# A change to a kernel

A Trainium2 kernel in raw Bass. Each change is traced through the code before it is run; then its result is given, and at the end why.

## The inputs

From the reference program:

~~~python
D_MODEL = 1024
BATCH = 1
SEQ = 256
DEPTH = 2
HEAD_DIM = 64
MIX_WIDTH = D_MODEL
GROUP_WIDTH = MIX_WIDTH // 2
N_HEADS = GROUP_WIDTH // HEAD_DIM
CONV_WIDTH = 31
MOBA_BLOCK = 256
MOBA_TOPK = 3
MOBA_Q_CHUNK = 32
NSA_KV_HEADS = 2
NSA_KV_WIDTH = NSA_KV_HEADS * HEAD_DIM
NSA_CMP_LEN = 32
NSA_CMP_STRIDE = 16
NSA_CMP_HIDDEN = 256
NSA_SEL_BLOCK = 64
NSA_TOPN = 16
NSA_WINDOW = 512
NSA_Q_CHUNK = 64
NSA_FORCE = 1e4
SWA_KV_HEADS = 2
SWA_KV_WIDTH = SWA_KV_HEADS * HEAD_DIM
SWA_WINDOW = 128
BAND_Q_BLOCK = 128
EPS = 1e-6
NEG = -1e30
TINY = 1e-30
EVEN_SIZES = (GROUP_WIDTH, GROUP_WIDTH, GROUP_WIDTH, GROUP_WIDTH, GROUP_WIDTH, GROUP_WIDTH, GROUP_WIDTH)
ODD_SIZES = (GROUP_WIDTH, NSA_KV_WIDTH, NSA_KV_WIDTH, NSA_KV_WIDTH, NSA_KV_WIDTH, NSA_KV_WIDTH,
             NSA_KV_WIDTH, 3 * N_HEADS, GROUP_WIDTH, GROUP_WIDTH, SWA_KV_WIDTH, SWA_KV_WIDTH, GROUP_WIDTH)
EVEN_IN = sum(EVEN_SIZES)
ODD_IN = sum(ODD_SIZES)
CHUNK = 64
MIX_WIDTH_2 = D_MODEL
D_FF = 2816
def setup_inputs(seed=0):
    out = dict(first_inputs(seed))
    for name, value in second_inputs(seed + 1).items():
        if name != "x":
            out[name + "_2"] = value
    return out
def setup_inputs(seed=0):
    import zlib
    import numpy as np
    out = dict(_drawn_inputs(seed))
    spreads = {}
    factors = {'norm_g': 2.797,
     'a_conv_b': 2.84,
     'a_ln_g': 5.279,
     'a_ln_b': 6.472,
     'b_qnorm_g': 8.0,
     'b_knorm_g': 8.0,
     'c_qnorm_g': 8.0,
     'c_knorm_cmp_g': 43.163,
     'c_knorm_slc_g': 8.0,
     'c_knorm_win_g': 8.0,
     'c_pos_k': 8.0,
     'c_pos_v': 43.056,
     'c_k_b1': 8.0,
     'c_k_b2': 35.782,
     'c_v_b1': 42.148,
     'c_v_b2': 25.993,
     'd_qnorm_g': 8.0,
     'd_knorm_g': 8.0,
     'd_sinks': 47.624,
     'a0_2': 20.44,
     'k_k_2': 200.0,
     'ln_x_b_2': 200.0,
     'ffn1_norm_2': 7.391,
     'mix_norm_2': 2.989,
     'w_lora_up_2': 8.0,
     'a_lora_up_2': 4.396,
     'k_a_2': 8.0,
     'r_k_2': 3.867,
     'ln_x_w_2': 45.834,
     'ffn2_norm_2': 7.537}
    for name, (base, spread) in spreads.items():
        noise = np.random.default_rng([zlib.crc32(name.encode()), seed]).standard_normal(out[name].shape)
        drawn = base * np.exp(spread * noise) if base else spread * noise
        out[name] = jnp.asarray(drawn.astype(out[name].dtype))
    for name, factor in factors.items():
        out[name] = (out[name] * factor).astype(out[name].dtype)
    return out
~~~

## The kernel

This version passes the check below. Parts that the changes do not touch are left out, as marked.

~~~python
from contextlib import ExitStack
import numpy as np
import concourse.bass as bass
from concourse import mybir
ALU = mybir.AluOpType
ACT = mybir.ActivationFunctionType
F32 = mybir.dt.float32
F32R = mybir.dt.float32r
AX_X = mybir.AxisListType.X
P = 128
T = 256
D = 1024
KT = D // P
NTT = T // P
DFF = 2816
FT = DFF // P
HD = 64
NH = 8
# ... lines 19 to 21 left out
CH = 64
# ... lines 23 to 25 left out
RING = 3 * SS
# ... lines 27 to 31 left out
INV_STEPS = 5
class Columns:
    def __init__(self):
        self.at, self.n = {}, 0
    def add(self, name, width):
        self.at[name] = (self.n, width)
        self.n += width
PAR = Columns()
for _name, _w in [("g%d" % i, KT) for i in range(8)] + [
        ("conv_w", 4 * CONV), ("conv_b", 4), ("a_ln_g", 4), ("a_ln_b", 4), ("b_q", 1), ("b_k", 1),
        ("c_q", 1), ("c_cmp", 1), ("c_slc", 1), ("c_win", 1), ("d_q", 1), ("d_k", 1),
        ("pos_k", 16), ("pos_v", 16), ("k_b1", 2), ("v_b1", 2), ("k_b2", 1), ("k_w2", 128), ("v_w2", 128)]:
    PAR.add(_name, _w)
for _l in range(2):
    for _name, _w in [("mu", 14), ("w0", 4), ("a0", 4), ("k_k", 4), ("k_a", 4), ("r_k", 4), ("ln_w", 4),
                      ("ln_b", 4)]:
# ... lines 48 to 55 stand in the diff
def constants():
    c = np.zeros((P, CST.n), np.float32)
    def put(name, a):
        o, w = CST.at[name]
        c[:, o:o + w] = np.asarray(a, np.float64).reshape(P, w)
    i, j = np.arange(P)[:, None], np.arange(P)[None, :]
    same = lambda s: (i // s) == (j // s)
    put("ident", i == j)
    put("ones", np.ones((P, P)))
    put("blk", same(HD))
    put("BD", same(HD))
    put("swap", (i // HD == j // HD) & ((i % HD + HD // 2) % HD == j % HD))
# ... lines 68 to 80 stand in the diff
    cos, sin = np.cos(ang).T, np.sin(ang).T
    cosf = np.concatenate([cos, cos, cos, cos], 0)
    sinf = np.concatenate([-sin, sin, -sin, sin], 0)
    put("cosq", cosf), put("sinq", sinf), put("cosk", cosf * 0.125), put("sink", sinf * 0.125)
    lg = np.log(1.0 - np.power(2.0, -5.0 - np.arange(4, dtype=np.float64)))
    dm = np.zeros((P, 2, 2, P))
    for e in range(2):
        for jj in range(2):
            dm[:, e, jj, :] = np.where(same(CH), np.exp(lg[2 * jj + e] * np.abs(i - j)), 0.0)
    put("DM", dm)
    tok = np.arange(T) % CH
# ... lines 92 to 135 left out
    return np.take(a, idx, axis=axis)
# ... lines 137 to 141 left out
    one = lambda a: cols_tile(a, slice(0, P))
# ... lines 143 to 182 left out
def parameters(x):
    p = np.zeros((P, PAR.n), np.float32)
    def put(name, a):
        o, w = PAR.at[name]
        p[:, o:o + w] = a.reshape(P, w)
    col = lambda v: v.reshape(-1, P).T
# ... lines 189 to 214 left out
    K = lambda t, tt: (t, 4, tt)
# ... lines 216 to 223 left out
def split_plan(kind):
    last = {}
    for n, (first, tiles, _) in enumerate(jobs_of(kind)):
# ... lines 227 to 231 left out
SPLIT = {kind: split_plan(kind) for kind in ("even", "odd", "mix")}
# ... lines 233 to 261 left out
def build(nc, x_in, stream, params, csts, bias_in, lora_in, final_g, vb2, sinks, out):
    ctx = ExitStack()
    with ctx:
        def sb(name, *shape):
            return ctx.enter_context(nc.sbuf_tensor(name, [P, *shape], F32))
        def flat(ap):
            return ap.rearrange("p a b -> p (a b)")
        names = {}
        def sem(name):
            if name not in names:
                names[name] = ctx.enter_context(nc.semaphore(name))
            return names[name]
        PS = ctx.enter_context(nc.psum_tensor("PS", [P, 8, 512], F32))
# ... lines 275 to 287 left out
        def cst(name, lo=0, n=None):
            o, w = CST.at[name]
            return CSTt[:, o + lo:o + (w if n is None else lo + n)]
        ident = cst("ident")
# ... lines 292 to 299 left out
        PROJ_END = 2 * (RING * D + KT * T)
        SPLIT_END = PROJ_END + 2 * SS * T
        place = [0]
        def at(*shape):
            n = int(np.prod(shape))
            o = place[0]
            place[0] = o + n
            assert o + n <= ARENA, o + n
            a = arena[:, o:o + n]
            if len(shape) == 1:
                return a
            letters = "abcdef"[:len(shape)]
            return a.rearrange(f"p ({' '.join(letters)}) -> p {' '.join(letters)}",
                               **{c: s for c, s in zip(letters, shape)})
# ... lines 314 to 321 left out
        place[0] = PROJ_END
        ZA = at(4, T)
# ... lines 324 to 333 left out
        ZB = at(4, T)
# ... lines 335 to 346 left out
        shared_end = place[0]
# ... lines 348 to 350 left out
        place[0] = shared_end
        Q2 = at(4, T)
        KSW = at(2, T)
        KD = at(T)
        X2 = at(2, 2, T)
        R = at(2, 16, 2, NCMP)
        place[0] = 0
# ... lines 358 to 366 stand in the diff
        STm = at(2, 2, 2, P)
# ... lines 368 to 374 stand in the diff
        shifted = at(2, T)
        chunk_end = at(4, NCH)
        wg = at(2, T)
        twd = at(T)
        sgd = at(T)
        kS, rS, vS = at(4, T), at(4, T), at(4, T)
        sw = at(4, T)
        aS = at(4, T)
        gS = at(4, T)
        kkr = at(4, T)
        csum = at(4, T)
        em = at(4, T)
        en = at(4, T)
        ep = at(4, T)
        qR, kR = at(2, T), at(2, T)
        Vret = at(NTT, 512)
# ... lines 391 to 402 stand in the diff
        RpT = rS
        Yl = kh
        FG = arena[:, SPLIT_END + KT * T:SPLIT_END + KT * T + D]
        def bc(ap, n):
            return ap.unsqueeze(2).broadcast_to([ap.shape[0], ap.shape[1], n])
        def rep(ap, n):
# ... lines 409 to 414 stand in the diff
            def __init__(self, eng, name):
                self.eng, self.sem, self.n = eng, sem(name), 0
            def __call__(self, ins):
                ins.then_inc(self.sem, 1)
# ... lines 419 to 426 left out
        def _(sp):
# ... lines 428 to 464 left out
            sp.wait_ge(sem("out_stored"), 16 * NTT)
# ... lines 466 to 470 left out
        def _(pool):
# ... lines 472 to 475 left out
            pool.wait_ge(sem("x_loaded"), 16 * NTT)
            pool.wait_ge(sem(f"w_loaded{NS - 1}"), 16)
            pool.dma_start(CSTt[:, CST_HEAD:], csts[:, CST_HEAD:]).then_inc(sem("const_loaded"), 16)
            pool.dma_start(FULL_BIAS.rearrange("p a b -> p (a b)"), bias_in[:, 0:NH * SPAN]).then_inc(sem("const_loaded"), 16)
            pool.dma_start(SINK, sinks.broadcast_to([P, NH])).then_inc(sem("const_loaded"), 16)
            pool.dma_start(VB2, vb2.broadcast_to([P, HD])).then_inc(sem("const_loaded"), 16)
# ... lines 482 to 494 left out
            pool.dma_start(FG, final_g.broadcast_to([P, D])).then_inc(sem("gain_loaded"), 16)
        @block.tensor
        def _(pe):
# ... lines 498 to 562 left out
            def attention(kind, qs, ks, cmp_step):
                units = attention_units(kind)
                u0, p0, n = UNIT0[kind], PAIR0[kind], len(units)
                for s in range(n + 3):
                    if s < n:
                        qn, j, e, kn, v, m, h, gate, pair, first, last = units[s]
                        rows = slice(e * HD, (e + 1) * HD)
# ... lines 570 to 586 left out
                    if 0 <= s - 3 < n:
                        v_ = s - 3
                        qn, j, e, kn, vc, m, h, gate, pair, first, last = units[v_]
# ... lines 590 to 722 left out
            def ffn(tr0, f0, n):
                def gate_up(i):
                    s = i % SS
                    for part in range(2):
                        if i == 0:
                            pe.wait_ge(sem("gu_lo"), 2 * f0 + part + 1)
# ... lines 729 to 771 left out
            def mixer(l, tr0, jb0, n):
# ... lines 773 to 802 left out
                pe.matmul(PS[:, 1, :], cst("swap"), flat(qR[:]), start=True, stop=True).then_inc(sem("rot_made"), 1)
                pe.matmul(PS[:, 2, :], cst("swap"), flat(kR[:]), start=True, stop=True).then_inc(sem("rot_made"), 1)
                pe.wait_ge(sem("g_copied"), l + 1)
                pe.wait_ge(sem("tilde_made"), l + 1)
                for i, src in enumerate((em, csum, en, vS)):
                    b = 4 + 2 * (i % 2)
                    if i >= 2:
                        pe.wait_ge(sem("tok_copied"), 4 * l + i - 1)
                    for c2 in range(NTT):
                        for j in range(4):
                            ins = pe.transpose(PS[:, b + c2, j * P:(j + 1) * P],
# ... lines 814 to 827 stand in the diff
                                           kW[:, j, c2 * P:(c2 + 1) * P], ident)
                ins.then_inc(sem("kw_made"), 1)
                pe.wait_ge(sem("kw_copied"), l + 1)
                pe.wait_ge(sem("st_masked"), 2 * l + 2)
                for c in range(3):
                    c2, q = c // 2, c % 2
                    b = (2, 3, 0)[c]
                    rows = slice(q * CH, (q + 1) * CH)
# ... lines 836 to 843 left out
                for e in range(2):
                    rows = slice(e * HD, (e + 1) * HD)
# ... lines 846 to 862 left out
                for j in range(2):
                    ins = pe.matmul(PS[:, 4 + j, :], cst("blk"), flat(sw[:, 2 * j:2 * j + 2, :]), start=True, stop=True)
# ... lines 865 to 867 left out
                prods = ((csum, em), (em, csum), (en, em), (csum, ep), (en, ep))
                for g in range(2):
                    cc = slice(g * P, (g + 1) * P)
                    for i, (lhs, rhs) in enumerate(prods):
                        m = 5 * g + i
                        b = 4 + 2 * (m % 2)
                        if m == 1:
# ... lines 875 to 964 stand in the diff
                    for c in range(1, 4):
                        ins = pe.matmul(PS[:, 2 + j // 2, (j % 2) * T + c * CH:(j % 2) * T + (c + 1) * CH],
                                        Sst3[:, c - 1, j, :], RpT[:, j, c * CH:(c + 1) * CH], start=True, stop=True)
                ins.then_inc(sem("ys_made"), 1)
                pe.wait_ge(sem("y_sum_made"), l + 1)
                for j in range(2):
                    ins = pe.matmul(PS[:, 4 + j, :], cst("blk"), flat(Yl[:, 2 * j:2 * j + 2, :]), start=True, stop=True)
# ... lines 972 to 993 left out
        def _(act):
# ... lines 995 to 997 left out
            def rstd(n):
                act.preload_act_table_set("natural_log_exp_and_others")
                for t in range(NTT):
                    if n:
                        act.wait_ge(sem("x_made"), 4 * (n - 1) + 2 * t + 2)
                    elif t == 0:
                        act.wait_ge(sem("x_loaded"), 16 * NTT)
# ... lines 1005 to 1010 left out
            def hT_split(n):
                for i in range(4):
                    act.wait_ge(sem("hT_made"), 4 * n + i + 1)
                    half, cols = slice(4 * (i % 2), 4 * (i % 2) + 4), slice((i // 2) * P, (i // 2 + 1) * P)
                    act.activation(Hh[:, half, cols], HTt[:, half, cols], ACT.Copy).then_inc(sem("hT_hi"), 1)
            now = {}
            def split_to(count):
                tiles, last, _ = SPLIT[now["kind"]]
                for q in range(now["done"], count):
                    tile = 3 * now["tr0"] + tiles[q]
                    act.wait_ge(sem(f"w_loaded{tile // 3 % NS}"), 16 * (tile // 3 // NS + 1))
                    if q >= RING:
                        act.wait_ge(sem("job_made"), now["jb0"] + last[tiles[q - RING]] + 1)
                    act.activation(Wh[:, q % RING], Wr[:, tile % (3 * NS)], ACT.Copy).then_inc(sem("tile_hi"), 1)
# ... lines 1025 to 1040 left out
            def square_and_copy(jb0, hn0, n, i, dst, width=512):
                ps = job_made(jb0, n)
                act.activation(sq[:, i, 0:width], ps[:, 0:width], ACT.Square).then_inc(sem("sq_made"), 1)
                act.activation(dst, ps[:, 0:width], ACT.Copy).then_inc(sem("job_out"), 1)
            def inv_root(dst, src, scale, bias=None, out_scale=None):
                done.wait(done(act.activation(dst, src, ACT.Ln, scale=scale, bias=cst("eps") if bias is None else bias)))
# ... lines 1047 to 1074 left out
            def even_layer(jb0, hn0):
# ... lines 1076 to 1081 left out
                for n in range(4, 8):
                    dst = Q1 if n < 6 else K1
                    j = 2 * (n % 2)
                    square_and_copy(jb0, hn0, n, n - 4, flat(dst[:, j:j + 2, :]))
                for n in range(8, 10):
                    act.activation(V[:, n - 8, :], job_made(jb0, n), ACT.Copy).then_inc(sem("job_out"), 1)
                act.preload_act_table_set("natural_log_exp_and_others")
                headnorms("even", hn0, range(4))
                for n in range(10, 14):
                    dst = ZB if n < 12 else ZA
                    j = 2 * (n % 2)
                    act.activation(flat(dst[:, j:j + 2, :]), job_made(jb0, n), ACT.Silu).then_inc(sem("job_out"), 1)
# ... lines 1094 to 1104 left out
            def odd_layer(jb0, hn0):
# ... lines 1106 to 1128 left out
                for n in range(6, 10):
                    dst = Q1 if n < 8 else Q2
# ... lines 1131 to 1136 left out
                for n in range(10, 14):
                    dst = ZA if n < 12 else ZB
                    j = 2 * (n % 2)
                    act.activation(flat(dst[:, j:j + 2, :]), job_made(jb0, n), ACT.Silu).then_inc(sem("job_out"), 1)
# ... lines 1141 to 1144 left out
                def hook(s):
                    if s == 2:
                        act.wait_ge(sem("pct_made"), 1)
                        act.activation(flat(PcT), PS[:, 2, :], ACT.Copy).then_inc(sem("pct_copied"), 1)
# ... lines 1149 to 1169 left out
            def ffn(tr0, f0):
# ... lines 1171 to 1173 left out
                def step(i, it=None):
# ... lines 1175 to 1178 left out
                    act.activation(Ah[:, s, :], aT[:, s, :], ACT.Copy).then_inc(sem("act_hi"), 1)
# ... lines 1180 to 1191 left out
            def mixer(l, jb0):
                act.wait_ge(sem("const_loaded"), CONSTS)
                def raw_copy(n):
# ... lines 1195 to 1197 left out
                    act.activation(raw[:, n % 2, :, 1:T + 1], ps, ACT.Copy).then_inc(sem("job_out"), 1)
# ... lines 1199 to 1218 left out
                act.activation(flat(gS), banks(4), ACT.Copy).then_inc(sem("g_copied"), 1)
                act.wait_ge(sem("kkr_made"), l + 1)
                act.activation(flat(kksq), flat(kkr), ACT.Square).then_inc(sem("kksq_made"), 1)
# ... lines 1222 to 1228 left out
                act.activation(flat(en), flat(csum), ACT.Exp, scale=KAPPA).then_inc(sem("decay_exp"), 1)
                act.wait_ge(sem("kkss_bounded"), l + 1)
                done.wait(done(act.activation(flat(sw), flat(sw), ACT.Ln, scale=KK_SCALE)))
                act.activation(flat(sw), flat(sw), ACT.Exp, scale=-0.5, bias=cst("kkb")).then_inc(sem("kkrs_made"), 1)
                for n, dst in ((7, qR), (8, kR)):
                    act.activation(flat(dst), job_made(jb0, n), ACT.Copy).then_inc(sem("job_out"), 1)
                for n in (9, 10):
                    act.activation(Vret[:, n - 9, :], job_made(jb0, n), ACT.Copy).then_inc(sem("job_out"), 1)
# ... lines 1237 to 1240 left out
                for i, dst in enumerate((None, Btok, Ktok, Vtok)):
                    act.wait_ge(sem("tok_made"), 4 * l + i + 1)
                    b = 4 + 2 * (i % 2)
                    for c2 in range(NTT):
# ... lines 1245 to 1247 left out
                        else:
                            ins = act.activation(dst[:, c2, :], PS[:, b + c2, :], ACT.Copy)
                    ins.then_inc(sem("tok_copied"), 1)
                act.wait_ge(sem("kw_made"), l + 1)
                act.activation(flat(Kwtok), PS[:, 1, :], ACT.Copy).then_inc(sem("kw_copied"), 1)
                act.preload_act_table_set("natural_log_exp_and_others")
                for e in range(2):
                    act.wait_ge(sem("oret_made"), 2 * l + e + 1)
                    act.activation(flat(Osq[:, 2 * e:2 * e + 2, :]), PS[:, e, :], ACT.Square)
                    ins = act.activation(flat(Oret[:, 2 * e:2 * e + 2, :]), PS[:, e, :], ACT.Copy)
                ins.then_inc(sem("osq_made"), 1)
                act.wait_ge(sem("oss_made"), l + 1)
# ... lines 1260 to 1280 stand in the diff
                inv_root(flat(aS), banks(6), 1.0 / HD, cst("lneps")).then_inc(sem("gn_rs_made"), 1)
            for n, (kind, l, tr0, jb0, f0, hn0) in enumerate(PHASES):
                rstd(n)
                if kind.startswith("ffn"):
# ... lines 1285 to 1298 left out
        def _(dve):
# ... lines 1300 to 1302 left out
            def normed(n, gain):
# ... lines 1304 to 1307 left out
                def part(i):
                    return slice(4 * (i % 2), 4 * (i % 2) + 4), slice((i // 2) * P, (i // 2 + 1) * P)
                def gained(i):
                    half, cols = part(i)
# ... lines 1312 to 1314 left out
                def low(i):
                    half, cols = part(i)
# ... lines 1317 to 1326 left out
            def split_to(count):
                tiles, last, _ = SPLIT[now["kind"]]
# ... lines 1329 to 1343 left out
            def add_to_x(n, factor):
                for t in range(NTT):
                    for half in range(2):
                        dve.wait_ge(sem("acc_made"), 4 * n + 2 * t + half + 1)
                        cols = slice(half * 512, (half + 1) * 512)
                        dve.scalar_tensor_tensor(X[:, t, cols], PS[:, 2 * t + half, :], factor, X[:, t, cols],
                                                 ALU.mult, ALU.add).then_inc(sem("x_made"), 1)
# ... lines 1351 to 1358 left out
            def attention(kind, z_of, hook):
                units = attention_units(kind)
                u0, p0, n = UNIT0[kind], PAIR0[kind], len(units)
                for s in range(n + 5):
                    if s < n:
# ... lines 1364 to 1370 left out
                        dve.scalar_tensor_tensor(S[:, r, :], PS[:, 4 + s % 2, 0:SPAN], HD ** -0.5,
                                                 (FULL_BIAS, WIN_BIAS)[m][:, h, :],
                                                 ALU.mult, ALU.add).then_inc(sem("s_biased"), 1)
# ... lines 1374 to 1381 left out
                    if 0 <= s - 1 < n:
# ... lines 1383 to 1386 left out
                        if m:
                            done.wait(done(dve.tensor_tensor(den[:, r, :], den[:, r, :], sexp[:, r, :], ALU.add)))
# ... lines 1389 to 1404 left out
            def even_layer(jb0, hn0):
# ... lines 1406 to 1410 left out
                for c in range(4):
                    dve.tensor_scalar(conv[:, c, :], hpad[:, c, 0:T], par("conv_w", c, 1), par("conv_b", c, 1),
                                      ALU.mult, ALU.add).then_inc(sem("conv_step"), 1)
# ... lines 1414 to 1441 left out
            def odd_layer(jb0, hn0):
# ... lines 1443 to 1463 left out
                for j in range(4):
                    rows = slice(32 * j, 32 * j + 32)
# ... lines 1466 to 1492 left out
                mask = cst("cmp_mask").rearrange("p (t n) -> p t n", t=2)
# ... lines 1494 to 1508 left out
            def split_gu(tr0, f0, i, it=None, parts=(0, 1)):
                for part in parts:
                    dve.wait_ge(sem("gu_hi"), turns(it, 2 * FLOOP, 2 * (f0 + i) + part + 1))
# ... lines 1512 to 1543 left out
            def mixer(l, jb0):
# ... lines 1545 to 1569 left out
                dve.tensor_tensor(flat(em), flat(csum), flat(sw), ALU.subtract).then_inc(sem("csum_made"), 1)
# ... lines 1571 to 1577 left out
                dve.tensor_scalar(flat(sw), banks(6), 1e-24, None, ALU.max).then_inc(sem("kkss_bounded"), 1)
# ... lines 1579 to 1582 left out
                done.wait(done(dve.scalar_tensor_tensor(flat(kh), flat(kh), 1.0, flat(kS), ALU.add, ALU.mult)))
                split_for(8)
                dve.wait_ge(sem("kkrs_made"), l + 1)
                done.wait(done(dve.tensor_tensor(flat(kkr), flat(kkr), flat(sw), ALU.mult)))
# ... lines 1587 to 1592 left out
                done.wait(done(dve.tensor_tensor(flat(csum), flat(kkr), flat(aS), ALU.mult)))
# ... lines 1594 to 1597 left out
                done.wait(done(dve.tensor_copy(chunk_end, ep.rearrange("p j (c t) -> p j c t", c=NCH)[:, :, :, CH - 1])))
                dve.tensor_tensor(flat(ep), flat(ep), flat(rS), ALU.mult).then_inc(sem("tilde_made"), 1)
                for n in range(10, 13):
                    split_for(n)
                for i, (a, c_, s_) in enumerate(((qR, "cosq", "sinq"), (kR, "cosk", "sink"))):
# ... lines 1603 to 1607 left out
                    done.wait(done(dve.tensor_tensor(a, a, tR, ALU.add)))
                dve.tensor_tensor(flat(qW), flat(qR), cst("QW"), ALU.mult)
                dve.tensor_tensor(flat(kW), flat(kR), cst("KW"), ALU.mult).then_inc(sem("ret_qk_made"), 1)
                dm = cst("DM").rearrange("p (e j n) -> p e j n", e=2, j=2)
                for e in range(2):
                    dve.wait_ge(sem("st_made"), 2 * l + e + 1)
# ... lines 1614 to 1635 left out
                dve.wait_ge(sem("tok_made"), 4 * l + 4)
                dve.tensor_tensor(flat(vS), banks(4), flat(vS), ALU.mult).then_inc(sem("bonus_made"), 1)
                dsts = (("XI", "M2"), (Lab, "SL"), (LakT, "SU"), (LrbT, "IU"), (LrkT, "IU"))
                for g in range(2):
# ... lines 1640 to 1660 stand in the diff
                dve.wait_ge(sem("state_sum"), 3 * l + 1)
                dve.tensor_tensor(Sst3[:, 0], PS[:, 6, :].rearrange("p (j n) -> p j n", j=4), EM, ALU.mult)\
                   .then_inc(sem("state_made"), 1)
                dve.wait_ge(sem("m_made"), 2 * l + 2)
                mt = Mt.rearrange("p c j n -> p (c j) n")
                done.wait(done(dve.tensor_tensor(mt, bank2(0, P), rep(cst("BD"), 8), ALU.mult)))
                dve.tensor_tensor(mt, mt, rep(ident, 8), ALU.add).then_inc(sem("m_masked"), 1)
                dve.wait_ge(sem("state_made"), 3 * l + 1)
                done.wait(done(dve.tensor_tensor(EM, rep(cst("BD"), 4), bc(chunk_end[:, :, 1], P), ALU.mult)))
# ... lines 1670 to 1680 stand in the diff
                        done.wait(done(dve.tensor_tensor(EM, rep(cst("BD"), 4), bc(chunk_end[:, :, 2], P), ALU.mult)))
                dve.wait_ge(sem("yl_copied"), 2 * l + 2)
                dve.wait_ge(sem("ys_made"), l + 1)
                for jj in range(2):
                    ys = PS[:, 2 + jj, :].rearrange("p (j t) -> p j t", j=2)[:, :, CH:T]
                    yl = Yl[:, 2 * jj:2 * jj + 2, CH:T]
                    ins = dve.tensor_tensor(yl, yl, ys, ALU.add)
                ins.then_inc(sem("y_sum_made"), 1)
                dve.wait_ge(sem("gn_sum"), 2 * l + 1)
                dve.scalar_tensor_tensor(flat(Yl), banks(4), -1.0 / HD, flat(Yl), ALU.mult, ALU.add)\
                   .then_inc(sem("y_centred"), 1)
                dve.wait_ge(sem("gn_rs_made"), l + 1)
                done.wait(done(dve.tensor_tensor(flat(Yl), flat(Yl), flat(aS), ALU.mult)))
# ... lines 1694 to 1697 left out
                done.wait(done(dve.tensor_tensor(flat(Yl), flat(Yl), flat(vS), ALU.add)))
                dve.tensor_tensor(flat(YT[:, 0:4, :]), flat(Yl), flat(gS), ALU.mult).then_inc(sem("y_mix_made"), 1)
# ... lines 1700 to 1730 left out
~~~

## The check

Each version is built for the chip and then run in the instruction-level simulator with its race detector on. The run must end, and the outputs must be finite and agree with the reference within bounds. A version can fail by a data race, a semaphore race, a deadlock, NaN or inf, wrong values, a read of memory that it has not written, or a refusal by the build. The simulator fills memory that was never written with NaN and refuses most reads of bytes that still belong to an earlier tile.

## Change 1, to the kernel above

~~~diff
--- before.py
+++ after.py
@@ -48,8 +48,8 @@
         PAR.add(f"{_name}{_l}", _w)
 CST = Columns()
 for _name, _w in [("ident", P), ("ones", P), ("blk", P), ("swap", P), ("eps", 1), ("lneps", 1), ("kkb", 1),
-                  ("SU", P), ("IU", P), ("SL", P), ("M2", P)] + [(f"M{4 << i}", P) for i in range(INV_STEPS)] + [
-        ("BD", P), ("cosq", T), ("sinq", T), ("cosk", T), ("sink", T), ("DM", 4 * P), ("QW", 2 * T), ("KW", 2 * T),
+                  ("SU", P), ("IU", P), ("SL", P), ("M2", P)] + [(f"M{4 << i}", CH // 2) for i in range(INV_STEPS)] + [
+        ("I64", CH), ("BD", P), ("cosq", T), ("sinq", T), ("cosk", T), ("sink", T), ("DM", 4 * P), ("QW", 2 * T), ("KW", 2 * T),
         ("g64", 2), ("scan", T), ("cmp_bias", 16 * NCMP), ("cmp_mask", 2 * NCMP)]:
     CST.add(_name, _w)
 CST_HEAD = CST.at["SU"][0]
@@ -68,13 +68,16 @@
     put("eps", np.full((P, 1), EPS))
     put("lneps", np.full((P, 1), LNX_EPS))
     put("kkb", np.full((P, 1), 0.5 * np.log(KK_SCALE)))
-    put("SU", same(CH) & (j > i))
-    put("IU", same(CH) & (j >= i))
-    put("SL", same(CH) & (j < i))
-    put("M2", same(2) & (j > i))
+    row, col = i % CH, j % CH
+    put("SU", col > row)
+    put("IU", col >= row)
+    put("SL", col < row)
+    put("M2", (row // 2 == col // 2) & (col > row))
+    put("I64", (row == col)[:, :CH])
     for k in range(INV_STEPS):
         s = 2 << k
-        put(f"M{2 * s}", same(2 * s) & ~same(s) & (j > i))
+        n = np.arange(CH // 2)[None, :]
+        put(f"M{2 * s}", (row // (2 * s) == n // s) & (row % (2 * s) < s))
     half = HD // 2
     inv = (1.0 / np.power(np.float32(10000.0), np.linspace(0.0, 1.0, half, dtype=np.float32))).astype(np.float32)
     ang = (np.arange(T, dtype=np.float32)[:, None] * inv[None, :]).astype(np.float32)
@@ -358,9 +361,9 @@
         AW = at(NTT, NH, 2, HD)
         Btok, Ktok, Vtok = at(NTT, 512), at(NTT, 512), at(NTT, 512)
         matrices = place[0]
-        Lab, LakT, LrbT, LrkT = ([at(NH, P) for _ in range(2)] for _ in range(4))
+        Lab, LakT, LrbT, LrkT = (at(2, NH, CH) for _ in range(4))
         assert place[0] <= PROJ_END
-        place[0] = matrices
+        place[0] = matrices + 4 * 2 * NH * CH
         qW, kW = at(2, T), at(2, T)
         tR = at(2, T)
         Kwtok = at(NTT, 256)
@@ -368,7 +371,7 @@
         RS = at(3, 2, P)
         Oret = at(4, T)
         ret_rs = at(4 * T)
-        assert place[0] <= matrices + 8 * NH * P
+        assert place[0] <= PROJ_END
         place[0] = PROJ_END
         kh = at(4, T)
         raw = at(2, 2, T + 1)
@@ -391,12 +394,17 @@
         gret = at(4, T)
         kksq = YT[:, 0:4, :]
         Osq = YT[:, 4:8, :]
-        as_matrices = lambda a: a.rearrange("p a b -> p (a b)").rearrange("p (m n) -> p m n", n=P)
-        XI = [as_matrices(kkr), as_matrices(kS)]
-        YI = [as_matrices(em), as_matrices(csum)]
-        GI = [as_matrices(en), as_matrices(aS)]
-        AU = [flat(a).rearrange("p (a n) -> p a n", a=2) for a in YI]
-        Mt = GI[0].rearrange("p (c j) n -> p c j n", c=2)
+        XI = flat(kkr).rearrange("p (g m n) -> p g m n", g=2, n=CH)
+        YI = flat(kS).rearrange("p (g s n) -> p g s n", g=2, n=P)
+        GI = flat(aS)[:, 0:2 * NH * CH // 2].rearrange("p (g m n) -> p g m n", g=2, n=CH // 2)
+        def place_of(j, e):
+            return 4 * (j % 2) + 2 * e + j // 2
+        def half(q):
+            return slice(q * CH, (q + 1) * CH)
+        def later_columns(a, s):
+            return a.rearrange("p m (b two i) -> p m b two i", two=2, i=s)[:, :, :, 1, :]
+        AU = [flat(a).rearrange("p (a n) -> p a n", a=2) for a in (em, csum)]
+        Mt = flat(en).rearrange("p (c j n) -> p c j n", c=2, n=P)
         aw = AW.rearrange("p a b c d -> p (a b c d)")
         Sst3 = aw[:, 0:3 * 4 * P].rearrange("p (c j n) -> p c j n", c=3, j=4)
         EM = aw[:, 3 * 4 * P:4 * 4 * P].rearrange("p (j n) -> p j n", j=4)
@@ -409,6 +417,8 @@
             return ap.unsqueeze(1).broadcast_to([ap.shape[0], n, ap.shape[1]])
         def banks(a, n=2):
             return PS[:, a:a + n, :].rearrange("p a b -> p (a b)")
+        def chunks_of(a, g):
+            return banks(a).rearrange("p (q m t) -> p m q t", q=2, t=CH)[:, 4 * g:4 * g + 4]
         def bank2(a, w):
             return banks(a).rearrange("p (a b) -> p a b", b=w)
         class Steps:
@@ -814,14 +824,15 @@
                                                src[:, j, c2 * P:(c2 + 1) * P], ident)
                     ins.then_inc(sem("tok_made"), 1)
                 pe.wait_ge(sem("ret_qk_made"), l + 1)
-                for e in range(2):
-                    rows = slice(e * HD, (e + 1) * HD)
-                    for j in range(2):
-                        for c2 in range(NTT):
-                            cc = slice(c2 * P, (c2 + 1) * P)
+                for j in range(2):
+                    for c2 in range(NTT):
+                        cc = slice(c2 * P, (c2 + 1) * P)
+                        for e in range(2):
+                            rows = slice(e * HD, (e + 1) * HD)
                             ins = pe.matmul(PS[:, 3 * (1 - e), (2 * j + c2) * P:(2 * j + c2 + 1) * P],
                                             kR[rows, j, cc], qR[rows, j, cc], start=True, stop=True)
-                    ins.then_inc(sem("st_made"), 1)
+                            if j == 1 and c2 == NTT - 1:
+                                ins.then_inc(sem("st_made"), 1)
                 for c2 in range(NTT):
                     for j in range(2):
                         ins = pe.transpose(PS[:, 1, (2 * c2 + j) * P:(2 * c2 + j + 1) * P],
@@ -875,90 +886,114 @@
                             pe.wait_ge(sem("tok_copied"), 4 * l + 4)
                         if m >= 2:
                             pe.wait_ge(sem("l_masked"), 10 * l + m - 1)
-                        for e in range(2):
-                            rows = slice(e * HD, (e + 1) * HD)
-                            for j in range(4):
-                                ins = pe.matmul(PS[:, b + e, j * P:(j + 1) * P], lhs[rows, j, cc], rhs[rows, j, cc],
-                                                start=True, stop=True)
+                        for j in range(4):
+                            o = (2 * (j % 2) + j // 2) * CH
+                            for q in range(2):
+                                tokens = slice(g * P + q * CH, g * P + (q + 1) * CH)
+                                for e in range(2):
+                                    rows = slice(e * HD, (e + 1) * HD)
+                                    ins = pe.matmul(PS[half(q), b + e, o:o + CH], lhs[rows, j, tokens],
+                                                    rhs[rows, j, tokens], start=True, stop=True)
                         ins.then_inc(sem("l_made"), 1)
                 for g in range(2):
-                    for e in range(2):
-                        for j in range(4):
+                    pe.wait_ge(sem("l_masked"), 10 * l + 5 * g + 3)
+                    for j in range(4):
+                        for e in range(2):
                             h = 2 * j + e
-                            if g == 0 and e == 0 and j == 0:
-                                pe.wait_ge(sem("l_masked"), 10 * l + 10)
-                            ins = pe.matmul(PS[:, g, h * HD:(h + 1) * HD], LakT[g][:, 4 * e + j, :],
-                                            Vtok[:, g, h * HD:(h + 1) * HD], start=True, stop=True)
+                            for q in range(2):
+                                ins = pe.matmul(PS[half(q), 2 * g + q, h * HD:(h + 1) * HD],
+                                                LakT[half(q), g, place_of(j, e), :],
+                                                Vtok[half(q), g, h * HD:(h + 1) * HD], start=True, stop=True)
                     ins.then_inc(sem("w1_made"), 1)
                 pe.wait_ge(sem("w1_copied"), 2 * l + 2)
+                pe.wait_ge(sem("l_masked"), 10 * l + 10)
                 for s in range(INV_STEPS):
                     for g in range(2):
                         pe.wait_ge(sem("xi_made"), 2 * l * (INV_STEPS + 1) + 2 * s + g + 1)
-                        for m in range(8):
-                            ins = pe.matmul(PS[:, 4 + 2 * g + m // 4, (m % 4) * P:(m % 4 + 1) * P],
-                                            Lab[g][:, m, :], XI[g][:, m, :], start=True, stop=True)
+                        later = later_columns(XI[:, g], 2 << s)
+                        for j in range(4):
+                            for e in range(2):
+                                o = (2 * e + j // 2) * P
+                                for q in range(2):
+                                    ins = pe.matmul(PS[half(j % 2), 4 + 2 * g + q, o:o + CH // 2],
+                                                    Lab[half(q), g, place_of(j, e), :],
+                                                    later[half(q), place_of(j, e)], start=True, stop=True)
                         ins.then_inc(sem("gi_made"), 1)
-                        for m in range(8):
-                            ins = pe.transpose(PS[:, 2 * g + m // 4, (m % 4) * P:(m % 4 + 1) * P],
-                                               XI[g][:, m, :], ident)
+                        pairs = XI[:, g].rearrange("p (a s) n -> p s a n", a=2)
+                        for m in range(4):
+                            ins = pe.transpose(PS[:, g, m * P:(m + 1) * P], pairs[:, m], ident)
                         ins.then_inc(sem("yi_made"), 1)
                     for g in range(2):
                         st = 2 * (INV_STEPS * l + s) + g
                         pe.wait_ge(sem("gi_masked"), st + 1)
                         pe.wait_ge(sem("yi_copied"), st + 1)
-                        for m in range(8):
-                            ins = pe.matmul(PS[:, 4 + 2 * g + m // 4, (m % 4) * P:(m % 4 + 1) * P],
-                                            YI[g][:, m, :], GI[g][:, m, :], start=True, stop=True)
+                        for m in range(4):
+                            for q in range(2):
+                                for a in range(2):
+                                    ins = pe.matmul(PS[half(q), 4 + 2 * g + a, m * P:m * P + CH // 2],
+                                                    YI[half(a), g, m, q * CH:(q + 1) * CH],
+                                                    GI[half(a), g, 4 * q + m, :], start=True, stop=True)
                         ins.then_inc(sem("xg_made"), 1)
                 for g in range(2):
                     pe.wait_ge(sem("xi_made"), 2 * l * (INV_STEPS + 1) + 2 * INV_STEPS + g + 1)
                     for h in range(NH):
-                        m = 4 * (h % 2) + h // 2
-                        ins = pe.matmul(PS[:, 4 + 2 * g + h // 4, (h % 4) * P:(h % 4 + 1) * P], XI[g][:, m, :],
-                                        AW[:, g, h].rearrange("p a b -> p (a b)"), start=True, stop=True)
+                        for q in range(2):
+                            ins = pe.matmul(PS[half(q), 4 * g + 2 * q + h // 4, (h % 4) * P:(h % 4 + 1) * P],
+                                            XI[half(q), g, place_of(h // 2, h % 2), :],
+                                            AW[half(q), g, h].rearrange("p a b -> p (a b)"), start=True, stop=True)
                     ins.then_inc(sem("au_made"), 1)
-                pe.wait_ge(sem("au_copied"), 2 * l + 2)
-                for c in (1, 2):
-                    g, q = c // 2, c % 2
-                    rows = slice(q * CH, (q + 1) * CH)
-                    for j in range(4):
-                        ins = pe.matmul(PS[:, c - 1, j * P:(j + 1) * P], AU[g][rows, 0, j * P:(j + 1) * P],
-                                        Btok[rows, g, j * P:(j + 1) * P], start=True, stop=True)
-                    ins.then_inc(sem("m_made"), 1)
+                pe.wait_ge(sem("au_copied"), 4 * l + 4)
+                for j in range(4):
+                    for c in (1, 2):
+                        g, q = c // 2, c % 2
+                        ins = pe.matmul(PS[:, c - 1, j * P:(j + 1) * P], AU[g][half(q), 0, j * P:(j + 1) * P],
+                                        Btok[half(q), g, j * P:(j + 1) * P], start=True, stop=True)
+                        if j == 3:
+                            ins.then_inc(sem("m_made"), 1)
                 def own(c, b, last):
                     g, q = c // 2, c % 2
-                    rows = slice(q * CH, (q + 1) * CH)
                     for j in range(4):
                         o = PS[:, b, j * P:(j + 1) * P]
-                        pe.matmul(o, Btok[rows, g, j * P:(j + 1) * P], AU[g][rows, 1, j * P:(j + 1) * P],
-                                  start=True, stop=False)
-                        ins = pe.matmul(o, Ktok[rows, g, j * P:(j + 1) * P], Vtok[rows, g, j * P:(j + 1) * P],
-                                        start=False, stop=last)
-                        if not last:
-                            ins = pe.matmul(o, Mt[:, c - 1, j, :], Sst3[:, c - 1, j, :], start=False, stop=True)
+                        pe.matmul(o, Btok[half(q), g, j * P:(j + 1) * P], AU[g][half(q), 1, j * P:(j + 1) * P],
+                                  start=(j == 0), stop=False, skip_group_check=True)
+                        ins = pe.matmul(o, Ktok[half(q), g, j * P:(j + 1) * P], Vtok[half(q), g, j * P:(j + 1) * P],
+                                        start=False, stop=last, skip_group_check=True)
+                    return ins
+                def carried(c, b):
+                    for j in range(4):
+                        ins = pe.matmul(PS[:, b, j * P:(j + 1) * P], Mt[:, c - 1, j, :], Sst3[:, c - 1, j, :],
+                                        start=False, stop=True, skip_group_check=True)
                     return ins
                 own(0, 6, True).then_inc(sem("state_sum"), 1)
+                own(1, 7, False)
                 for g in range(2):
                     for j in range(4):
-                        for e in range(2):
-                            m, h = 4 * e + j, 2 * j + e
-                            ins = pe.matmul(PS[e * HD:(e + 1) * HD, 2 + g, j * P:(j + 1) * P], AU[g][:, 0, h * HD:(h + 1) * HD],
-                                            LrbT[g][:, m, :], start=True, stop=True)
+                        for q in range(2):
+                            for e in range(2):
+                                h, o = 2 * j + e, (4 * g + j) * CH
+                                ins = pe.matmul(PS[half(e), 2 + q, o:o + CH], AU[g][half(q), 0, h * HD:(h + 1) * HD],
+                                                LrbT[half(q), g, place_of(j, e), :], start=True, stop=True)
                     ins.then_inc(sem("rp_made"), 1)
                 pe.wait_ge(sem("m_masked"), l + 1)
                 pe.wait_ge(sem("state_made"), 3 * l + 1)
-                own(1, 7, False).then_inc(sem("state_sum"), 1)
+                carried(1, 7).then_inc(sem("state_sum"), 1)
+                own(2, 0, False)
                 for g in range(2):
                     for j in range(4):
-                        for e in range(2):
-                            m, h = 4 * e + j, 2 * j + e
-                            o = PS[e * HD:(e + 1) * HD, 4 + g, j * P:(j + 1) * P]
-                            pe.matmul(o, AU[g][:, 1, h * HD:(h + 1) * HD], LrbT[g][:, m, :], start=True, stop=False)
-                            ins = pe.matmul(o, Vtok[:, g, h * HD:(h + 1) * HD], LrkT[g][:, m, :],
-                                            start=False, stop=True)
-                    ins.then_inc(sem("yl_made"), 1)
-                pe.wait_ge(sem("state_made"), 3 * l + 2)
-                own(2, 6, False).then_inc(sem("state_sum"), 1)
+                        for part in range(2):
+                            for q in range(2):
+                                for e in range(2):
+                                    h, o = 2 * j + e, (4 * g + j) * CH
+                                    lhs = AU[g][half(q), 1] if part == 0 else Vtok[half(q), g]
+                                    ins = pe.matmul(PS[half(e), 4 + q, o:o + CH], lhs[:, h * HD:(h + 1) * HD],
+                                                    (LrbT, LrkT)[part][half(q), g, place_of(j, e), :],
+                                                    start=(part == 0), stop=(part == 1))
+                    if g == 0:
+                        ins.then_inc(sem("yl_made"), 1)
+                        pe.wait_ge(sem("state_made"), 3 * l + 2)
+                        carried(2, 0).then_inc(sem("state_sum"), 1)
+                    else:
+                        ins.then_inc(sem("yl_made"), 1)
                 pe.wait_ge(sem("rp_added"), 2 * l + 2)
                 pe.wait_ge(sem("state_made"), 3 * l + 3)
                 for j in range(4):
@@ -1260,21 +1295,23 @@
                 inv_root(ret_rs, banks(2), 1.0 / P).then_inc(sem("ret_rs_made"), 1)
                 for g in range(2):
                     act.wait_ge(sem("w1_made"), 2 * l + g + 1)
-                    act.activation(AW[:, g, :, 1, :], PS[:, g, :].rearrange("p (h n) -> p h n", n=HD), ACT.Copy)\
-                       .then_inc(sem("w1_copied"), 1)
+                    for q in range(2):
+                        ins = act.activation(AW[half(q), g, :, 1, :],
+                                             PS[half(q), 2 * g + q, :].rearrange("p (h n) -> p h n", n=HD), ACT.Copy)
+                    ins.then_inc(sem("w1_copied"), 1)
                 for s in range(INV_STEPS):
                     for g in range(2):
                         act.wait_ge(sem("yi_made"), 2 * (INV_STEPS * l + s) + g + 1)
-                        act.activation(flat(YI[g]), banks(2 * g), ACT.Copy).then_inc(sem("yi_copied"), 1)
+                        act.activation(flat(YI[:, g]), PS[:, g, :], ACT.Copy).then_inc(sem("yi_copied"), 1)
                 for g in range(2):
                     act.wait_ge(sem("au_made"), 2 * l + g + 1)
-                    act.activation(AU[g].rearrange("p a (h n) -> p a h n", n=HD),
-                                   banks(4 + 2 * g).rearrange("p (h a n) -> p a h n", a=2, n=HD), ACT.Copy)\
+                    act.activation(AU[g][half(0)].rearrange("p a (h n) -> p a h n", n=HD),
+                                   banks(4 * g)[half(0)].rearrange("p (h a n) -> p a h n", a=2, n=HD), ACT.Copy)\
                        .then_inc(sem("au_copied"), 1)
                 for g in range(2):
                     act.wait_ge(sem("yl_made"), 2 * l + g + 1)
-                    act.activation(Yl[:, :, g * P:(g + 1) * P], PS[:, 4 + g, :].rearrange("p (j t) -> p j t", j=4),
-                                   ACT.Copy).then_inc(sem("yl_copied"), 1)
+                    tokens = Yl[:, :, g * P:(g + 1) * P].rearrange("p j (q t) -> p j q t", q=2)
+                    act.activation(tokens, chunks_of(4, g), ACT.Copy).then_inc(sem("yl_copied"), 1)
                 act.wait_ge(sem("y_centred"), l + 1)
                 act.activation(flat(sw), flat(Yl), ACT.Square).then_inc(sem("ysq_made"), 1)
                 act.wait_ge(sem("gn_sum"), 2 * l + 2)
@@ -1640,21 +1677,29 @@
                     for i, (dst, mask) in enumerate(dsts):
                         m = 5 * g + i
                         dve.wait_ge(sem("l_made"), 10 * l + m + 1)
-                        d = XI[g] if dst == "XI" else dst[g]
-                        dve.tensor_tensor(d, bank2(4 + 2 * (m % 2), P), rep(cst(mask), 8), ALU.mult)\
+                        d = (XI if dst == "XI" else dst)[:, g].rearrange("p (a e i) n -> p e a (i n)", a=2, e=2)
+                        b = 4 + 2 * (m % 2)
+                        dve.tensor_tensor(d, PS[:, b:b + 2, 0:4 * CH].rearrange("p e (a n) -> p e a n", a=2),
+                                          rep(cst(mask), 2).unsqueeze(1).broadcast_to([P, 2, 2, P]), ALU.mult)\
                            .then_inc(sem("l_masked"), 1)
                 for g in range(2):
                     dve.wait_ge(sem("l_masked"), 10 * l + 5 * g + 1)
-                    dve.tensor_tensor(XI[g], XI[g], rep(ident, 8), ALU.add).then_inc(sem("xi_made"), 1)
+                    dve.tensor_tensor(XI[:, g], XI[:, g], rep(cst("I64"), NH), ALU.add).then_inc(sem("xi_made"), 1)
                 for s in range(INV_STEPS):
                     for g in range(2):
                         dve.wait_ge(sem("gi_made"), 2 * (INV_STEPS * l + s) + g + 1)
-                        dve.tensor_tensor(GI[g], bank2(4 + 2 * g, P), rep(cst(f"M{4 << s}"), 8), ALU.mult)\
-                           .then_inc(sem("gi_masked"), 1)
+                        dve.tensor_tensor(GI[:, g], bank2(4 + 2 * g, P)[:, :, 0:CH // 2], rep(cst(f"M{4 << s}"), NH),
+                                          ALU.mult).then_inc(sem("gi_masked"), 1)
                     for g in range(2):
                         dve.wait_ge(sem("xg_made"), 2 * (INV_STEPS * l + s) + g + 1)
-                        dve.tensor_tensor(flat(XI[g]), flat(XI[g]), banks(4 + 2 * g), ALU.add)\
-                           .then_inc(sem("xi_made"), 1)
+                        later = later_columns(XI[:, g], 2 << s)
+                        more = bank2(4 + 2 * g, P)[:, :, 0:CH // 2].rearrange("p m (b i) -> p m b i", i=2 << s)
+                        dve.tensor_tensor(later, later, more, ALU.add).then_inc(sem("xi_made"), 1)
+                for g in range(2):
+                    dve.wait_ge(sem("au_made"), 2 * l + g + 1)
+                    dve.tensor_copy(AU[g][half(1)].rearrange("p a (h n) -> p a h n", n=HD),
+                                    banks(4 * g + 2)[half(1)].rearrange("p (h a n) -> p a h n", a=2, n=HD))\
+                       .then_inc(sem("au_copied"), 1)
                 dve.wait_ge(sem("au_made"), 2 * l + 2)
                 em_at = done(dve.tensor_tensor(EM, rep(cst("BD"), 4), bc(chunk_end[:, :, 0], P), ALU.mult))
                 done.wait(em_at)
@@ -1670,11 +1715,12 @@
                 for g in range(2):
                     dve.wait_ge(sem("rp_made"), 2 * l + g + 1)
                     cc = slice(g * P, (g + 1) * P)
-                    dve.tensor_tensor(RpT[:, :, cc], PS[:, 2 + g, :].rearrange("p (j t) -> p j t", j=4),
-                                      ep[:, :, cc], ALU.add).then_inc(sem("rp_added"), 1)
+                    dve.tensor_tensor(RpT[:, :, cc].rearrange("p j (q t) -> p j q t", q=2), chunks_of(2, g),
+                                      ep[:, :, cc].rearrange("p j (q t) -> p j q t", q=2), ALU.add)\
+                       .then_inc(sem("rp_added"), 1)
                 for c in (1, 2):
                     dve.wait_ge(sem("state_sum"), 3 * l + c + 1)
-                    dve.tensor_tensor(Sst3[:, c], PS[:, 8 - c if c == 1 else 6, :].rearrange("p (j n) -> p j n", j=4),
+                    dve.tensor_tensor(Sst3[:, c], PS[:, 7 if c == 1 else 0, :].rearrange("p (j n) -> p j n", j=4),
                                       EM, ALU.mult).then_inc(sem("state_made"), 1)
                     if c == 1:
                         dve.wait_ge(sem("state_made"), 3 * l + 2)
~~~

### Trace

1. Hunks in order.
 - Constants: `M4`..`M64` shrink to width 32, `I64` is added, and `SU`/`IU`/`SL`/`M2` repeat per 64 columns.
 - Arena: `Lab`, `LakT`, `LrbT`, `LrkT` become `at(2, NH, CH)`; `qW`..`ret_rs` move behind them.
 - Views: `XI` on `kkr`, `YI` on `kS`, `GI` on `aS`, `AU` on `em`/`csum`, `Mt` on `en`; `chunks_of` is new.
 - PE: `st` loop order; the L products, `w1`, inverse steps, `au`, `m`, `own`/`carried`, `rp` and `yl` on 64-row chunks.
 - ACT: `w1`, `YI`, half of `AU`, and `Yl` copies. DVE: masks, `GI`, `XI` update, other half of `AU`, `RpT`, state from bank 0.

2. Does the arena fit? `AW` is 2048 floats and the three token tiles 3072, so `matrices` = 5120. The four L tiles take 4096. From 9216: `qW`, `kW`, `tR`, `Kwtok` 2048, `STm` 1024, `RS` 768, `Oret` 1024, `ret_rs` 1024, ending at 15104. `PROJ_END` = 2(3·SS·1024 + 2048). The old assert needed 13312, so SS is at least 2 and `PROJ_END` at least 16384. It fits with 1280 floats to spare.

3. Do masks and slots agree? Product (j, e, q) goes to `PS[half(q), b + e, o:o + CH]` with o = (2(j%2) + j//2)·64. The destination view `(a e i)` gives slot 4a + 2e + i with a = j%2, i = j//2, which is `place_of`. The source `(a n)` with n = 128 reads a·128 + i·64. They agree, and each operand has three free dims. `rep(cst(f"M{4 << s}"), NH)` is [P, 8, 32], matching `GI[:, g]`.

4. Does the inverse step keep its meaning? For s = 0, `later` takes 32 columns as 16 blocks of 2; for s = 2, 4 blocks of 8; for s = 4, one block of 32. `gi` puts (j, e, q) in partitions half(j%2), bank 4+2g+q, slot 2e + j//2, so `GI` index is 4q + 2e + j//2. `xg` reads `GI[half(a), g, 4*q+m, :]` and writes half(q), bank 4+2g+a, slot m. `bank2` numbers that 4a + m, again `place_of`. Mask `(row // (2 * s) == n // s) & (row % (2 * s) < s)` is the old upper block over later columns. The algebra closes. Whether the builder takes the 3-D operand `pairs[:, m]` in a transpose is not shown.

5. Can two row tiles collide in a bank? The Trainium skill states that TensorE writes from different row tiles of one tiling mode into one bank and quadrant collide. The L products use row e with bank b+e; `w1` row q with 2g+q; `gi` row q with 4+2g+q; `xg` row a with 4+2g+a; `au` row q with 4g+2q+h//4; `rp` and `yl` row q with 2+q and 4+q. For `m_made`, c=1 is row 1 in bank 0 and c=2 row 0 in bank 1. Each pair is separate.

6. May `w1` write banks 2 and 3 now? `inv_root(ret_rs, banks(2), ...)` reads them on ACT. `w1` waits `l_masked`, incremented on DVE. In the old layout `Oret` and `ret_rs` covered 8960..11008 of the arena, and `LrbT[0]` at 9216 was written at m = 3. The unseen DVE lines of the passing version therefore must have come after the `ret_rs` use before that loop. This rests on inference from the aliasing, but it points to order.

7. `st_made`: the increments sit on the last e=0 and last e=1 matmul. MATMULs complete in program order, so DVE's 2l+1 covers bank 3 and 2l+2 covers bank 0.

8. `au_copied`: ACT and DVE each add two per layer, and PE waits 4l+4, the whole total, so no subset meets it. ACT reads banks 4g, 4g+1 on half 0; DVE reads 4g+2, 4g+3 on half 1. For g=0 that is banks 0..3 while PE fills 4..7 for g=1. Banks are disjoint.

9. State sums. `own` starts only at j==0 over 128 output partitions, clearing the bank's bits; j=1..3 overwrite where bits are clear and then accumulate. `own(1, 7, False)` stays open until `carried(1, 7)`. `own(2, 0, False)` follows the `m_masked` wait, by which time DVE has read banks 0 and 1. DVE takes c=2 from bank 0, matching.

10. Now `rp`. It writes `PS[half(e), 2 + q, o:o + CH]`, o = (4g+j)·64. For g=0 that is banks 2 and 3, columns 0..255, then `ins.then_inc(sem("rp_made"), 1)`. For g=1 it is banks 2 and 3 again, columns 256..511, with no wait between. DVE at g=0 does `dve.wait_ge(sem("rp_made"), 2 * l + g + 1)`, that is 2l+1, and reads `chunks_of(2, g)`: both banks 2 and 3, all partitions. Formerly g had its own bank `2 + g`.
 Does anything hold DVE until g=1 is written? Its earlier waits are `state_sum` 3l+1, `m_made` 2l+2 and `state_made` 3l+1, all satisfiable from work issued before `rp`. Does anything hold PE? Its next wait, `m_masked`, comes after both g. So DVE may read banks 2 and 3 while PE writes them in the same quadrants.

11. Does disjointness of columns save it? The skill's PSUM page says that a different address in the same bank and quadrant still collides, and tells authors to guard by bank × quadrant. So the pair is an unordered PE write against a DVE read.

12. Is `yl` the same? At g=0 the matmuls fill banks 4 and 5, columns 0..255, and increment `yl_made`. PE then waits `state_made` 3l+2, a DVE event, runs `carried(2, 0)`, and writes g=1 to banks 4 and 5. ACT waits `yl_made` 2l+1 and reads `chunks_of(4, 0)`, both banks. PE waits for no `yl_copied` before g=1. This is a second unordered pair, PE against ACT.

13. Rest: `ys` waits `rp_added` 2l+2 before reusing banks 2 and 3. The `blk` sum into banks 4 and 5 waits `y_sum_made`, which follows `yl_copied` 2l+2. `GI` uses 512 floats of `aS`, rewritten only at the end. `EM` and `Sst3` overwrite `AW` after `au_made` 2l+2.

14. Weighing: values, space and semaphore counts trace clean. What remains is that splitting by q instead of g left both g trips of `rp` and of `yl` in one bank pair, with the consumer released after the first trip. `rp` is met first. The forecast is a data race reported as a PSUM bank conflict between PE and DVE on banks 2 and 3. The doubt is whether the detector judges by bank or by bytes, since the bytes are disjoint.

Verdict before the run: it fails with a data race (chance of passing: 32 in 100).

### Result

The version was refused by the build.

~~~text
AssertionError: matmul: the stationary operand (lhsT) lowers to [[34400, 128], [256, 2], [1, 64]], which must be a [K, M] pattern with exactly one free dimension (got 3 dims including the partition dim); slice or rearrange lhsT so its free dims merge (the compiler back end: "RHS AP can only have one free dimension")
  line 1775, in kernel: build(nc, *args, out)
  line 506, in build: @block.tensor
  line 1025, in _: mixer(l, tr0, jb0, n)
  line 924, in mixer: ins = pe.transpose(PS[:, g, m * P:(m + 1) * P], pairs[:, m], ident)
~~~

## Trying a fix

The message refuses `pairs[:, m]` as the stationary operand of `pe.transpose`: it lowers to 128 partitions at step 34400, then [256, 2] and [1, 64]. `pairs` joins slots m and 4 + m of `XI[:, g]`. They lie 4·CH = 256 floats apart, while each holds only 64, so the free dims cannot merge. The changed line `pairs = XI[:, g].rearrange(...)` set this off. Step 4 left it open. One slot per transpose, written to `half(a)`, gives one free dim and the same packed result; renumbering `place_of` would touch masks, products and views. Separately, steps 10 to 12 hold: PE may write bank pairs 2, 3 and 4, 5 for g = 1 while DVE or ACT reads them for g = 0. Both readers have to wait for both trips.

~~~diff
--- before.py
+++ after.py
@@ -920,7 +920,7 @@
                                                     later[half(q), place_of(j, e)], start=True, stop=True)
                         ins.then_inc(sem("gi_made"), 1)
-                        pairs = XI[:, g].rearrange("p (a s) n -> p s a n", a=2)
                         for m in range(4):
-                            ins = pe.transpose(PS[:, g, m * P:(m + 1) * P], pairs[:, m], ident)
+                            for a in range(2):
+                                ins = pe.transpose(PS[half(a), g, m * P:(m + 1) * P], XI[:, g, 4 * a + m, :], ident)
                         ins.then_inc(sem("yi_made"), 1)
                     for g in range(2):
@@ -1310,5 +1310,5 @@
                        .then_inc(sem("au_copied"), 1)
                 for g in range(2):
-                    act.wait_ge(sem("yl_made"), 2 * l + g + 1)
+                    act.wait_ge(sem("yl_made"), 2 * l + 2)
                     tokens = Yl[:, :, g * P:(g + 1) * P].rearrange("p j (q t) -> p j q t", q=2)
                     act.activation(tokens, chunks_of(4, g), ACT.Copy).then_inc(sem("yl_copied"), 1)
@@ -1714,5 +1714,5 @@
                 done.wait(done(dve.tensor_tensor(EM, rep(cst("BD"), 4), bc(chunk_end[:, :, 1], P), ALU.mult)))
                 for g in range(2):
-                    dve.wait_ge(sem("rp_made"), 2 * l + g + 1)
+                    dve.wait_ge(sem("rp_made"), 2 * l + 2)
                     cc = slice(g * P, (g + 1) * P)
                     dve.tensor_tensor(RpT[:, :, cc].rearrange("p j (q t) -> p j q t", q=2), chunks_of(2, g),
~~~

Each transpose now reads 128 partitions by 64 adjacent columns and writes 64 by 128, so rows 64a + n of bank g match what `YI` expects. Counts stay the same. The later waits cannot deadlock: both `rp` trips precede the PE wait on `m_masked`, and the second `yl` trip needs no `yl_copied`. The risk is the builder's view of a transpose at partition 64, or an unseen build fault later. A pass is more likely than not. Chance of passing: 77 in 100.

The patched version was refused by the build.

~~~text
DOES NOT COMPILE: (Matmult: I-3583)Source Kernel "kernel:"File "kernel.py",line 924 [INTERNAL_ERROR] [NCC_IBIR151] PSUM partition on transpose matrix multiplication outputs must be 0, got partition 64 instead!
[cut]
~~~

### A second try, on top of the first

The first fault is gone: the one-slot operand was accepted, but the first patch fell short. The message, cut after its first stack frames, names line 924, the patched `pe.transpose`: "PSUM partition on transpose matrix multiplication outputs must be 0, got partition 64 instead!" With a = 1, `half(a)` is `slice(64, 128)`, so the instruction in transpose mode starts at partition 64. `YI` needs the second slot there, because `xg` reads `YI[half(a), g, m, ...]`. The rule named is about transposes. The version that passed already ran ordinary matmuls into `PS[e * HD:(e + 1) * HD, 2 + g, ...]` from 128 rows and 64 columns. An ordinary matmul with `ident` as moving operand computes slot.T @ ident, the same 64 by 128 result. The other printed transposes start at partition 0.

~~~diff
--- before.py
+++ after.py
@@ -922,5 +922,6 @@
                         for m in range(4):
                             for a in range(2):
-                                ins = pe.transpose(PS[half(a), g, m * P:(m + 1) * P], XI[:, g, 4 * a + m, :], ident)
+                                ins = pe.matmul(PS[half(a), g, m * P:(m + 1) * P], XI[:, g, 4 * a + m, :], ident,
+                                                start=True, stop=True)
                         ins.then_inc(sem("yi_made"), 1)
                     for g in range(2):
~~~

Partition 64 is allowed for an ordinary fp32 matmul, as the old `rp` and `yl` show. Operands, places, order and the `yi_made` count stay. Each product has one factor of one and otherwise zeros, so finite fp32 values should come through unchanged; `swap` already permutes data this way. Both halves use all 128 rows, so no second row tile enters the bank. What remains is a later fault that the two refusals hid. Chance of passing: 84 in 100.

The patched version passed the check.

The run confirms that the one-slot operand builds and that an ordinary identity matmul may write at partition 64; the patched version was not run on a chip. The refusal is cured for the check. The two longer waits give up the overlap of g = 0 reads with g = 1 matmuls, and no run tested them alone. The first cause's "Both readers have to wait for both trips" is too strong: PE could instead wait for the g = 0 reads before its g = 1 writes. One bank per g would not do by itself, since it would put both row tiles q in one bank.

## Why change 1 failed

The deciding rule comes from the first message: a stationary operand may have just one free dimension. A transpose computes `in.T @ identity` (the Trainium skill, "TensorE: Matmul & The Clock Gate"), so the data is that operand. Before the change, `XI[g][:, m, :]` was one contiguous run of 128.

The second message gives another rule: the PSUM output of a transpose has to start at partition 0. The old transposes wrote `PS[:, ...]`. The ordinary fp32 matmul here is not bound by it.

On a chip. The build refuses this version, so no program exists and nothing reaches a chip.

The trace in hindsight. Step 4 reached the operand and left it: "Whether the builder takes the 3-D operand `pairs[:, m]` in a transpose is not shown." It was not lowered to strides, and step 14 dropped it from the ranking. The other printed stationary operands have one free run, such as `kW[:, j, c2 * P:(c2 + 1) * P]` and `YI[half(a), g, m, q * CH:(q + 1) * CH]`, which made this one stand out.

Step 14 put first a race that needs a built program. The pairs in steps 10 and 12 follow from the printed waits and the skill's bank rule, but no run showed what the check makes of them. The kernel before the change has neither, since each g had its own bank there; the patched version orders both by its longer waits.

Step 6 holds: the aliasing at 9216 puts the `ret_rs` use before the write at m = 3, and the printed mask loop contains no such use, so it likely precedes the loop. Banks 2 and 3 belong to `w1` at g = 1, which waits 10l + 8.

To carry over. When a change regroups the slots that feed a matmul or transpose as the stationary operand, write its pattern as step and count pairs and check that the free dims merge into one, and that a transpose's output starts at partition 0, before weighing any race that needs a built program.
